# A change to a kernel

A Trainium2 kernel in raw Bass for eight cores. Each change is traced through the code before it is run; then its result is given, and at the end why.

## The inputs

From the reference program:

~~~python
D_MODEL = 1024
BATCH = 32
SEQ = 256
DEPTH = 2
DEC_BATCH = 2
DEC_SEQ = 1024
PAST_LEN = 256
GRID_W = 64
ROPE_THETA = 10000.0
EPS = 1e-6
NEG_INF = -1e30
Q_BLOCK = 128
CONV_CH = D_MODEL // 2
CONV_WIDTH = 31
DIFF_HEADS = 4
DIFF_SUB_DIM = 64
DIFF_V_DIM = 2 * DIFF_SUB_DIM
DIFF_WIDTH = DIFF_HEADS * DIFF_V_DIM
HEAD_DIM = 64
GQA_HEADS = D_MODEL // HEAD_DIM
GQA_KV_HEADS = 4
GQA_GROUP = GQA_HEADS // GQA_KV_HEADS
WINDOW = 128
FFN_HIDDEN = -(-8 * D_MODEL // (3 * 256)) * 256
N_MOD = 6
def setup_inputs(seed: int = 0) -> dict:
    key = jax.random.key(seed)
    ks = iter(jax.random.split(key, 40))
    def nrm(shape, scale):
        return jax.random.normal(next(ks), shape, jnp.float32) * scale
    D = D_MODEL
    s = D ** -0.5
    return {
        'x_prompt': nrm((BATCH, SEQ, D), 1.0),
        'x_sample': nrm((DEC_BATCH, DEC_SEQ, D), 1.0),
        'cache_k0': nrm((DEC_BATCH, PAST_LEN, DIFF_HEADS, 2, DIFF_SUB_DIM), 1.0),
        'cache_v0': nrm((DEC_BATCH, PAST_LEN, DIFF_HEADS, DIFF_V_DIM), 1.0),
        'cache_k1': nrm((DEC_BATCH, PAST_LEN, GQA_KV_HEADS, HEAD_DIM), 1.0),
        'cache_v1': nrm((DEC_BATCH, PAST_LEN, GQA_KV_HEADS, HEAD_DIM), 1.0),
        'c': nrm((DEC_BATCH, D), 1.0),
        'c_ctx': nrm((D,), 1.0),
        'l0_mod_w': nrm((D, N_MOD * D), 0.3 * s),
        'l0_mod_b': nrm((N_MOD * D,), 0.02),
        'l0_norm_g': 1.0 + nrm((4, D), 0.02),
        'l0_w_in': nrm((D, 2 * CONV_CH + 3 * DIFF_WIDTH), s),
        'l0_conv_w': nrm((CONV_WIDTH, 1, CONV_CH), CONV_WIDTH ** -0.5),
        'l0_conv_b': nrm((CONV_CH,), 0.02),
        'l0_conv_ln_g': 1.0 + nrm((CONV_CH,), 0.02),
        'l0_conv_ln_b': nrm((CONV_CH,), 0.02),
        'l0_lambda': nrm((4, DIFF_SUB_DIM), 0.1),
        'l0_subln_g': 1.0 + nrm((DIFF_V_DIM,), 0.02),
        'l0_w_out': nrm((CONV_CH + DIFF_WIDTH, D), (CONV_CH + DIFF_WIDTH) ** -0.5),
        'l0_w_gu': nrm((D, 2 * FFN_HIDDEN), s),
        'l0_w_down': nrm((FFN_HIDDEN, D), FFN_HIDDEN ** -0.5),
        'l1_mod_w': nrm((D, N_MOD * D), 0.3 * s),
        'l1_mod_b': nrm((N_MOD * D,), 0.02),
        'l1_norm_g': 1.0 + nrm((4, D), 0.02),
        'l1_w_qkv': nrm((D, (GQA_HEADS + 2 * GQA_KV_HEADS) * HEAD_DIM), s),
        'l1_sink': nrm((GQA_HEADS,), 0.5),
        'l1_w_out': nrm((GQA_HEADS * HEAD_DIM, D), (GQA_HEADS * HEAD_DIM) ** -0.5),
        'l1_w_gu': nrm((D, 2 * FFN_HIDDEN), s),
        'l1_w_down': nrm((FFN_HIDDEN, D), FFN_HIDDEN ** -0.5),
    }
~~~

## The kernel

This version passes the check below. Parts that the changes do not touch are left out, as marked.

~~~python
import math
from contextlib import ExitStack
from itertools import chain
import numpy as np
import concourse.bass as bass
import concourse.mybir as mybir
from concourse.bass_utils import run_bass_kernel_spmd
F32 = mybir.dt.float32
BF16 = mybir.dt.bfloat16
AF = mybir.ActivationFunctionType
ALU = mybir.AluOpType
AX = mybir.AxisListType
D = 1024
FF = 2816
JC = 22
# ... lines 16 to 18 left out
JH = 11
RING = 12288
# ... lines 21 to 28 left out
    def mark(self, *events):
        self.n += 1
        self._note(events)
        return self.h, 1
# ... lines 33 to 50 left out
    def take(self, key, at=None):
# ... lines 52 to 61 left out
    def then_inc(self, h, n):
        return self
# ... lines 64 to 71 left out
    def wait_ge(self, h, value):
        if value > self.seen.get(h, 0):
            self.seen[h] = value
            self.e.wait_ge(h, value)
def pull(filler, n):
    for _ in range(n):
        next(filler, None)
def build_program():
# ... lines 80 to 89 left out
    def ready(ev):
        return EV[ev] if counted else (None, 0)
# ... lines 92 to 109 left out
    wq1_d = din("w_q1", [2, 128, 4096])
    wkv1_d = din("w_kv1", [2, 128, 2048])
    wout_d = [din("w_out0", [2, 128, 4096]), din("w_out1", [2, 128, 4096])]
    wgu_d = [din("w_gu0", [JC, 128, 2048]), din("w_gu1", [JC, 128, 2048])]
    wdn_d = [din("w_down0", [2, 8, 128, JH * 128]), din("w_down1", [2, 8, 128, JH * 128])]
# ... lines 115 to 130 left out
    v1_d = dout("v1", [1024, 256])
    def sb(name, shape, dt):
        return stack.enter_context(nc.sbuf_tensor("s_" + name, list(shape), dt))
    xT = sb("x", [128, 3, 8, 512], F32)
    hT = sb("h", [128, 3, 8, 512], BF16)
    M = sb("m", [128, 3, 8, 512], F32)
    R1 = sb("r1", [128, 16928], BF16)
    ring = sb("ring", [128, RING], BF16)
    sqr = sb("sqr", [128, 4, 512], BF16)
# ... lines 140 to 146 stand in the diff
    perm_t = sb("permb", [128, 128], BF16)
    condT_t = sb("condT", [128, 16], F32)
    sc_t = sb("sc", [128, 16], BF16)
# ... lines 150 to 163 left out
    def r1(a, n):
        return R1[:, a:a + n]
# ... lines 166 to 178 left out
    v1 = [r1(g * 6176 + 5120, 1056).rearrange("p (t k e) -> p t k e", t=4, k=4) for g in range(2)]
# ... lines 180 to 182 left out
    mask1_t = r1(15424, 768)
    rope1 = [msf[:, 2592:3104], msf[:, 3104:3616]]
    hTT = msb[:, 0:4096].rearrange("p (c t) -> p c t", c=8)
# ... lines 186 to 196 stand in the diff
    DVE_DONE = signal("dve_done")
    FIRST = signal("first_landed")
# ... lines 199 to 207 left out
    PS = Rotation([b[:, :] for b in banks])
    SQ = Rotation([sqr[:, i, :] for i in range(4)])
# ... lines 210 to 216 stand in the diff
    PP0 = Rotation([msb[:, 4096 + i * 512:4608 + i * 512] for i in range(4)])
    OD = Rotation([msf[:, 3072:3584]])
    XB0 = Rotation([msb[:, 7168 + i * 512:7680 + i * 512] for i in range(2)])
# ... lines 220 to 225 left out
    def span(l, g):
        return (128, 256) if l == 1 and g == 2 else (0, 512)
    PIECES = []
    PLACE = {}
# ... lines 230 to 236 stand in the diff
                if PLACE[PIECES[j][0]][1] < start + n and start < PLACE[PIECES[j][0]][1] + PLACE[PIECES[j][0]][2]]
        BEFORE.append(over + ([i - NSEM] if i >= NSEM else []))
        PLACE[tag] = (i, start, n)
        PIECES.append((tag, n, src))
# ... lines 241 to 269 stand in the diff
        return ring[:, start:start + n].rearrange("p (a b) -> p a b", b=b)
    DGRP = [(0, 8), (8, 16), (16, 24), (24, 31)]
    HALO = [(0, 15, 0), (15, 30, 527)]
    ALL = (0, 1, 2, 3, 4, 5, 6, 7)
    NORM_UNITS = 22
    def pe_program(e):
        w = Waiter(e)
        turn = {}
        def piece(tag, b):
            w.wait_ge(*ready(("landed", tag)))
            return wview(tag, b)
        def bank(key, pool):
            turn[pool] = turn.get(pool, -1) + 1
            ap, old = PS.take(key, pool[turn[pool] % len(pool)])
            w.wait_ge(*freed(old))
            return ap
        def sum_part(key, c, W, pool):
            bk = bank((key, "sum"), pool) if c == 0 else PS[(key, "sum")]
            w.wait_ge(*ready((key, "sq", c)))
            ev = [("free", (key, "sq", c))] + ([(key, "sum")] if c == 7 else [])
            e.matmul(bk[:, 0:W], ones_t[:, :], SQ[(key, "sq", c)][:, 0:W], start=c == 0, stop=c == 7).then_inc(*PE_DONE.mark(*ev))
        def h_proj(out, key, wv, c0, hn, h, s0, W, *last):
            for k in range(8):
                w.wait_ge(*ready((hn, "h", k)))
                m = e.matmul(out, wv[:, k, c0:c0 + 128], h[:, k, s0:s0 + W], start=k == 0, stop=k == 7)
            m.then_inc(*PE_DONE.mark(key, *last))
        def v_proj(out, key, wv, c0, n, hn, h, t0, *last):
            for k in range(8):
                w.wait_ge(*ready((hn, "h", k)))
                m = e.matmul(out, h[:, k, t0:t0 + 128], wv[:, k, c0:c0 + n], start=k == 0, stop=k == 7)
            m.then_inc(*PE_DONE.mark(key, *last))
        def mod_piece(l, i, pool):
            wv = piece(("mod", l, i), 512)
            bk = bank(("mod", l, i), pool)
            w.wait_ge(*ready("sc"))
            for fc in range(4):
                for k in range(8):
                    m = e.matmul(bk[:, fc * 2:fc * 2 + 2], wv[:, k, fc * 128:(fc + 1) * 128], sc_t[:, 2 * k:2 * k + 2], start=k == 0, stop=k == 7)
            m.then_inc(*PE_DONE.mark(("used", ("mod", l, i)), ("mod", l, i)))
        def swap(key, W, XB, pool):
# ... lines 310 to 312 left out
            e.matmul(b2[:, 0:W], perm_t[:, :], XB[(key, "xb")][:, 0:W], start=True, stop=True).then_inc(*PE_DONE.mark((key, "swap"), ("free", (key, "xb"))))
        def turned(key, pool):
            bt = bank((key, "T"), pool)
            w.wait_ge(*ready("tables"))
            w.wait_ge(*ready((key, "o")))
            ob = OB[(key, "o")]
            for qt in range(2):
                m = e.matmul(bt[:, qt * 128:(qt + 1) * 128], ob[:, qt * 128:(qt + 1) * 128], ident_t[:, :], start=True, stop=True)
            m.then_inc(*PE_DONE.mark((key, "T"), ("free", (key, "o"))))
        def ln_sums(g, pool):
            for what in ("lnx", "lnq"):
                bk = bank((what, g, "sum"), pool)
                for c in range(4):
                    w.wait_ge(*ready((what, g, c)))
                    ev = [("free", (what, g, c))] + ([(what, g, "sum")] if c == 3 else [])
                    e.matmul(bk, ones_t[:, :], SQ[(what, g, c)], start=c == 0, stop=c == 3).then_inc(*PE_DONE.mark(*ev))
# ... lines 329 to 334 left out
        def norms(post, pre, g, W, pool):
            for u in range(NORM_UNITS):
                if 3 <= u <= 10:
                    sum_part(pre, u - 3, W, pool)
                yield
        def mixed_out(l, g, pool, sums_pool):
# ... lines 341 to 375 stand in the diff
            for c in range(8):
                down(l, 1, g, c)
                if c >= 2:
                    sum_part(key, c - 2, W, (7,))
                yield
            for c in (6, 7):
                sum_part(key, c, W, (7,))
# ... lines 383 to 387 left out
        def glu0(i, g):
            tag = ("in", 0, i)
            wv = piece(tag, 512)
            for cc in range(2):
# ... lines 392 to 394 left out
                bg = bank(("g", 0, g, c), ALL)
# ... lines 396 to 402 left out
        for n, what in ((2, "q"), (3, "k")):
            wv = piece(("in", 0, n), 512)
# ... lines 405 to 408 left out
        wv = piece(("in", 0, 4), 512)
# ... lines 410 to 466 left out
        wv = piece(("in", 2, 3), 512)
# ... lines 468 to 476 left out
        wv = piece(("in", 2, 4), 512)
# ... lines 478 to 491 left out
        wv = piece(("in", 2, 2), 512)
# ... lines 493 to 498 left out
        out_a, out_b = mixed_out(0, 0, (0, 1, 2, 3, 4, 5), (7,)), mixed_out(0, 1, (0, 1, 2, 3, 4, 5), (6,))
# ... lines 500 to 513 left out
        def s0_taps():
            for c in range(4):
                bk = bank(("conv", 2, c), (3,))
                w.wait_ge(*ready(("zm", c)))
                for gi in range(4):
# ... lines 519 to 521 left out
                    for j in range(j0, j1):
                        m = e.matmul(bk, DIAG[("diag", i)][:, j - j0, :], zS[:, c, j:j + 512], start=j == 0, stop=j == 30)
                        if j == j1 - 1:
                            m.then_inc(*PE_DONE.mark(("free", ("diag", i)), *([("conv", 2, c)] if gi == 3 else [])))
                        yield
        def s0_out(u):
# ... lines 528 to 532 left out
            for qt in range(2):
                ok = ("O", 2, n, qt)
                bo = bank(ok, (4 + qt,)) if r == 0 else PS[ok]
# ... lines 536 to 541 left out
                if r == 9 and qt == 0:
                    m.then_inc(*PE_DONE.mark(ok))
            m.then_inc(*PE_DONE.mark(("free", pk), *([("O", 2, n, 1)] if r == 9 else [])))
        taps = s0_taps()
        na = norms(("m", 0, 0), ("b", 0, 0), 0, 512, (7,))
        nb = norms(("m", 0, 1), ("b", 0, 1), 1, 512, (7,))
        pull(na, 1)
        pull(nb, 1)
        both = chain(na, nb)
        s0_scores(0)
        s0_scores(1)
# ... lines 553 to 558 stand in the diff
            if r == 6 and u >= 10:
                turned(("O", 2, u // 10 - 1), (6,))
            s0_out(u)
        pull(both, 2 * NORM_UNITS)
        ln_sums(2, (0, 1, 2))
        turned(("O", 2, 7), (6,))
# ... lines 565 to 630 stand in the diff
                k0 = s * 256 + t * 128
                m = e.matmul(bs[:, t * 256:(t + 1) * 256], k1[g][pr, c // 4, k0:k0 + 128], q1[g][pr, c, s * 256:(s + 1) * 256], start=True, stop=True)
            m.then_inc(*PE_DONE.mark(("S", 1, g, i)))
        def out1(g, i):
# ... lines 635 to 641 stand in the diff
            for qt in range(2):
                o = bo[:, (hp * 2 + qt) * 65:(hp * 2 + qt) * 65 + 65]
# ... lines 644 to 647 left out
            m.then_inc(*PE_DONE.mark(("free", pk), *([ok] if hp == 1 else [])))
        def attn1(g):
            scores1(g, 0)
            scores1(g, 1)
            for i in range(32):
# ... lines 653 to 662 stand in the diff
            pr = slice(hp * 64, (hp + 1) * 64)
# ... lines 664 to 666 left out
            for k2 in range(3):
                bs = bank(("S", 1, 2, i, k2), (0, 1, 2))
                for (kt, b0, q0, n) in S1_TILES[k2]:
                    m = e.matmul(bs[:, b0:b0 + n], k1[2][pr, c // 4, kt * 128:(kt + 1) * 128], q1[2][pr, c, q0:q0 + n], start=True, stop=True)
                m.then_inc(*PE_DONE.mark(("S", 1, 2, i, k2)))
        def out_s1(i):
            c, hp = divmod(i, 2)
            ok = ("O", 1, 2, c)
            bo = bank(ok, (3,)) if hp == 0 else PS[ok]
            w.wait_ge(*ready(("vones1", 2)))
# ... lines 677 to 684 left out
            m.then_inc(*PE_DONE.mark(*[("free", ("P", 1, 2, i, k2)) for k2 in range(3)], *([ok] if hp == 1 else [])))
        def attn_s1():
            scores_s(0)
            for i in range(16):
                if i + 1 < 16:
                    scores_s(i + 1)
                yield
                if i % 2 == 1 and i >= 3:
# ... lines 693 to 717 stand in the diff
            pull(nb, 1 if i >= 11 else 0)
        pull(na, NORM_UNITS)
# ... lines 720 to 745 left out
        da, db, ds = down_last(1, 0), down_last(1, 1), down_last(1, 2)
# ... lines 747 to 753 left out
    def act_program(e):
        w = Waiter(e)
        def square(key, c, W, src, ev):
            buf, old = SQ.take((key, "sq", c))
            w.wait_ge(*freed(old))
            w.wait_ge(*ready(ev))
            e.activation(out=buf[:, 0:W], in_=src, func=AF.Square, bias=0.0, scale=1.0).then_inc(*ACT_DONE.mark((key, "sq", c)))
# ... lines 761 to 774 left out
        def copy_out(out, src, ev, *marks):
            w.wait_ge(*ready(ev))
            e.activation(out=out, in_=src, func=AF.Copy, bias=0.0, scale=1.0).then_inc(*ACT_DONE.mark(*marks, ("free", ev)))
# ... lines 778 to 839 left out
        def norms(post, pre, g, W):
            kind, l = pre[0], pre[1]
            x0, Wx = (0, 512) if kind == "a" else span(l, g)
# ... lines 843 to 852 left out
        def mixed_out(l, g):
            x0, W = span(l, g)
            key = ("m", l, g)
            for c in range(8):
                if l == 1 and g < 2:
# ... lines 858 to 863 stand in the diff
                if c:
                    square(key, c - 1, W, M[:, g, c - 1, 0:W], (key, "M", c - 1))
# ... lines 866 to 868 left out
        def gate_up(l, j, g):
            x0, W = span(l, g)
            key = ("gate", l, g, j)
            t, old = TA.take(key + ("silu",))
            w.wait_ge(*freed(old))
            w.wait_ge(*ready(key))
            e.activation(out=t[:, 0:W], in_=PS[key][:, 0:W], func=AF.Silu, bias=0.0, scale=1.0).then_inc(*ACT_DONE.mark(key + ("silu",), ("free", key)))
# ... lines 876 to 881 stand in the diff
            for c in range(8):
                if c:
                    square(key, c - 1, W, M[:, g, c - 1, 0:W], ("F1", l, g, c - 1))
                yield
            square(key, 7, W, M[:, g, 7, 0:W], ("F1", l, g, 7))
# ... lines 887 to 956 left out
        out_a, out_b = mixed_out(0, 0), mixed_out(0, 1)
# ... lines 958 to 962 left out
        na = norms(("m", 0, 0), ("b", 0, 0), 0, 512)
        nb = norms(("m", 0, 1), ("b", 0, 1), 1, 512)
# ... lines 965 to 986 left out
        ln_silu(2)
# ... lines 988 to 1023 stand in the diff
                key = ("q", 1, g, i)
# ... lines 1025 to 1029 left out
            for i in range(2):
# ... lines 1031 to 1035 left out
                yield
            for t in range(4):
                key = ("v", 1, g, t)
# ... lines 1039 to 1045 stand in the diff
            expo(("S", 1, g, 1), ("P", 1, g, 1), PP1, 512)
            for i in range(32):
                if i + 2 < 32:
                    expo(("S", 1, g, i + 2), ("P", 1, g, i + 2), PP1, 512)
                yield
# ... lines 1051 to 1053 left out
        def attn_s1():
            exp_s(0)
            for i in range(16):
# ... lines 1057 to 1081 stand in the diff
            pull(nb, 1 if i >= 11 else 0)
        pull(na, NORM_UNITS)
# ... lines 1084 to 1109 left out
        da, db, ds = down_last(1, 0), down_last(1, 1), down_last(1, 2)
# ... lines 1111 to 1120 left out
    def dve_program(e):
# ... lines 1122 to 1135 left out
        def mod_piece(l, i):
            w.wait_ge(*ready(("mod", l, i)))
            w.wait_ge(*ready(("modb", l)))
            e.tensor_tensor(mpar[l][:, i * 8:i * 8 + 8], PS[("mod", l, i)][:, 0:8], modb_t[:, i * 8:i * 8 + 8], ALU.add).then_inc(*DVE_DONE.mark(("mraw", l, i), ("free", ("mod", l, i))))
# ... lines 1140 to 1150 left out
        def keep(key, out, src):
            w.wait_ge(*ready(key + ("staged",)))
            e.tensor_copy(out, src).then_inc(*DVE_DONE.mark(key + ("kept",)))
# ... lines 1154 to 1236 left out
        def ln_scaled(g):
            for c in range(4):
# ... lines 1239 to 1242 left out
                e.tensor_tensor(u, M[:, g, c, :], RS[(("ln", g), "rstd")], ALU.mult).then_inc(*DVE_DONE.mark(("u", g, c), *([("free", (("ln", g), "rstd"))] if c == 3 else [])))
# ... lines 1244 to 1250 left out
        def norms(post, pre, g, W):
            kind, l = pre[0], pre[1]
            x0, Wx = (0, 512) if kind == "a" else span(l, g)
# ... lines 1254 to 1260 left out
        def mixed_out():
            for c in range(8):
                yield
        def gate_up(l, j, g):
            x0, W = span(l, g)
# ... lines 1266 to 1279 stand in the diff
            e.memset(R1[:, g * 8464:g * 8464 + 2288], 0.0).then_inc(*DVE_DONE.mark("zpad"))
            e.memset(vP[g][:, :, :, 128:130], 1.0).then_inc(*DVE_DONE.mark("vones0"))
# ... lines 1282 to 1293 left out
        e.tensor_tensor(t1[:, 0:64], lam_v[:, 0:64], lam_v[:, 64:128], ALU.mult).then_inc(*DVE_DONE.mark())
        e.tensor_tensor(t1[:, 64:128], lam_v[:, 128:192], lam_v[:, 192:256], ALU.mult).then_inc(*DVE_DONE.mark("lamprod"))
# ... lines 1296 to 1301 left out
        e.tensor_scalar(lamw[:, 5:6], lamw[:, 4:5], -LAM_INIT0, None, ALU.add).then_inc(*DVE_DONE.mark())
        e.tensor_scalar(lamw[:, 6:7], subg_t[:, 0:1], 1.0 - LAM_INIT0, None, ALU.mult).then_inc(*DVE_DONE.mark("lam"))
# ... lines 1304 to 1341 left out
        for c in range(4):
# ... lines 1343 to 1348 left out
            e.tensor_tensor(zS[:, c, :], zS[:, c, :], valid_t, ALU.mult).then_inc(*DVE_DONE.mark(("zm", c)))
# ... lines 1350 to 1353 left out
        out_a, out_b = mixed_out(), mixed_out()
        pull(out_a, 9)
        pull(out_b, 9)
        na = norms(("m", 0, 0), ("b", 0, 0), 0, 512)
        nb = norms(("m", 0, 1), ("b", 0, 1), 1, 512)
        pull(na, 1)
        pull(nb, 1)
        both = chain(na, nb)
        for u in range(80):
# ... lines 1363 to 1373 stand in the diff
        ln_stats(2)
        ln_scaled(2)
# ... lines 1376 to 1413 stand in the diff
                key, i = items[n]
                if n < 8:
# ... lines 1416 to 1426 left out
            for t in range(4):
                if g == 2:
# ... lines 1429 to 1435 stand in the diff
            heads_in(("O", 1, g, n), hT[:, g, c, s * 256:(s + 1) * 256], *([("mix", 1, g, c)] if s == 1 or g == 2 else []))
        def attn1(g):
            for i in range(32):
# ... lines 1439 to 1448 stand in the diff
                w.wait_ge(*ready(pk))
                e.tensor_tensor(PP1[pk][:, 0:384], PP1[pk][:, 0:384], mask1_t[:, k2 * 384:(k2 + 1) * 384], ALU.mult).then_inc(*DVE_DONE.mark(pk + ("masked",)))
        def attn_s1():
            w.wait_ge(*ready(("ctx", 1)))
            mask_s(0)
            for i in range(16):
# ... lines 1455 to 1458 left out
                if i % 2 == 1:
                    if n:
# ... lines 1461 to 1489 stand in the diff
            pull(nb, 1 if i >= 11 else 0)
        pull(na, NORM_UNITS)
# ... lines 1492 to 1514 left out
        da, db, ds = down_last(1, 0), down_last(1, 1), down_last(1, 2)
# ... lines 1516 to 1526 left out
    def pool_program(e):
        w = Waiter(e)
        for i, (tag, n, src) in enumerate(PIECES):
# ... lines 1530 to 1534 left out
            if tag == ("in", 2, 1):
                w.wait_ge(*ready("attended0"))
                e.dma_start(out=kS[:, :, 1024:1280], in_=ck0T_d.rearrange("p (c t) -> p c t", c=4)).then_inc(*CTX_IN[0].mark16())
# ... lines 1538 to 1544 stand in the diff
                for t in range(2):
                    e.dma_start(out=v1[2][:, 4 + t, :, 0:64], in_=cv1_d[t * 128:(t + 1) * 128, :].rearrange("p (k e) -> p k e", k=4)).then_inc(*CTX_IN[1].mark16(("ctx", 1)))
            for j in BEFORE[i]:
                w.wait_ge(*ready(("used", PIECES[j][0])))
            start = PLACE[tag][1]
            e.dma_start(out=ring[:, start:start + n], in_=src).then_inc(*LANDED[i % NSEM].mark16(("landed", tag)))
    def sp_program(e):
# ... lines 1552 to 1554 left out
        def store(key, l, g, what, out, src):
            w.wait_ge(*ready(key + ("staged",)))
            e.dma_start(out=out, in_=src).then_inc(*KV_OUT[2 * g + (1 if what == "v" else 0)].mark16(("stored", l, g, what)))
        def store_y(g, ycol):
            x0, W = span(1, g)
            for c in range(8):
                w.wait_ge(*ready(("x", ("f", 1, g), c)))
                e.dma_start(out=yT_d[c * 128:(c + 1) * 128, ycol:ycol + W], in_=xT[:, g, c, x0:x0 + W]).then_inc(*Y_OUT[g].mark16(("y", g)))
# ... lines 1563 to 1577 left out
        for g in range(2):
            w.wait_ge(*ready(("stored", 0, g, "v")))
            w.wait_ge(*ready(("v", 0, g, 3, "kept")))
        for g in range(2):
            e.dma_start(out=M[:, g, 4:8, :], in_=xt_d[:, g * 2048:(g + 1) * 2048].rearrange("p (c t) -> p c t", c=4)).then_inc(*X_IN[3].mark16(("xin", 3)))
        w.wait_ge(*ready(("aT", "t", 7)))
        for i in range(4):
            e.dma_start(out=rope0[i // 2][i % 2], in_=rope_d[i]).then_inc(*ROPE_IN[0].mark16(("rope", 0)))
# ... lines 1586 to 1588 left out
        def stores1(g):
# ... lines 1590 to 1596 stand in the diff
            e.dma_start(out=rope1[i], in_=rope_d[i]).then_inc(*ROPE_IN[1].mark16(("rope", 1)))
        stores1(1)
        store_y(0, 0)
        store_y(1, 512)
        store_y(2, 1024)
        for s in KV_OUT + Y_OUT:
# ... lines 1603 to 1611 left out
    with nc.Block() as block:
        @block.tensor
        def _(e):
            pe_program(e)
        @block.scalar
        def _(e):
            act_program(e)
        @block.vector
        def _(e):
            dve_program(e)
        @block.gpsimd
        def _(e):
            pool_program(e)
        @block.sync
        def _(e):
# ... lines 1627 to 1632 left out
    half = q // 32
# ... lines 1634 to 1758 left out
~~~

## The check

Each version is built for the chip and then run in the instruction-level simulator with its race detector on. The run must end, and the outputs must be finite and agree with the reference within bounds. A version can fail by a data race, a semaphore race, a deadlock, NaN or inf, wrong values, a read of memory that it has not written, or a refusal by the build. The simulator fills memory that was never written with NaN and refuses most reads of bytes that still belong to an earlier tile. The race detector takes semaphore waits and drains, with what follows from them, as order. Queue order serves between TensorE's matmuls and transposes, except in the row-tile case below; on another engine it does not order a compute instruction's write after an earlier compute instruction's read, whatever the distance. It also counts as data races, when nothing orders them, two engines on one PSUM bank and 32-partition quadrant, reads included; two matmuls from different row tiles of one tiling mode into one bank and quadrant; and two Pool instructions in which different Q7 cores both read or both write the same 16 partitions, the cores being counted from each operand's start partition. A wait on an engine's compute instruction covers its earlier compute instructions. Most reads of SBUF or PSUM bytes last written under another tensor's name are refused, padding included.

## Change 1, to the kernel above

~~~diff
--- before.py
+++ after.py
@@ -140,7 +140,7 @@
     rstd_t = sb("rstd", [128, 2, 512], F32)
     tact_t = sb("tact", [128, 3, 512], F32)
     tdve_t = sb("tdve", [128, 4, 512], F32)
-    ob_t = sb("ob", [128, 2, 256], BF16)
+    ob_t = sb("ob", [128, 3, 256], BF16)
     diag_t = sb("diag", [128, 2, 8, 128], BF16)
     ones_t = sb("ones", [128, 128], BF16)
     ident_t = sb("identb", [128, 128], BF16)
@@ -186,11 +186,15 @@
     rope0 = [[M[:, 1, 4, :], M[:, 1, 5, :]], [M[:, 1, 6, :], M[:, 1, 7, :]]]
     def lam_t():
         return M[:, 2, 0, 0:256]
+    def v_staged(g, t):
+        return M[:, g, 2 + t // 2, (t % 2) * 256:(t % 2) * 256 + 256]
     def xtt(c):
         return M[:, c // 4, 4 + c % 4, :]
-    def hid(j, g, W):
-        a = (j % JH) * 1536 + g * 512
-        return R1[:, a:a + W]
+    def hid(l, j, g, W):
+        i = j % JH
+        if l == 0 and g == 2:
+            return r1(15424 + i * 512, 512) if i < 2 else M[:, 1, 3 + (i - 1) // 2 if i < 10 else 3, :].bitcast(BF16)[:, (i % 2) * 512:(i % 2) * 512 + 512]
+        return r1(i * 1536 + g * 512, W)
     banks = [stack.enter_context(nc.psum_tensor("ps%d" % i, [128, 512], F32)) for i in range(8)]
     PE_DONE = signal("pe_done")
     ACT_DONE = signal("act_done")
@@ -210,7 +214,7 @@
     RS = Rotation([rstd_t[:, i, :] for i in range(2)])
     TA = Rotation([tact_t[:, i, :] for i in range(3)])
     TD = Rotation([tdve_t[:, i, :] for i in range(4)])
-    OB = Rotation([ob_t[:, i, :] for i in range(2)])
+    OB = Rotation([ob_t[:, i, :] for i in range(3)])
     DEN = Rotation([den_t[:, i, :] for i in range(4)])
     SS = Rotation([ss_t[:, i, :] for i in range(4)])
     DIAG = Rotation([diag_t[:, i, :, :] for i in range(2)])
@@ -230,7 +234,7 @@
     BEFORE = []
     def plan(tag, n, src):
         start = (PLACE[PIECES[-1][0]][1] + PLACE[PIECES[-1][0]][2]) if PIECES else 0
-        if start + n > RING or (tag[0] == "dn" and tag[2:] == (1, 0)):
+        if start + n > RING or (tag[0] == "dn" and tag[2:] == (1, 0, 0)):
             start = 0
         i = len(PIECES)
         over = [j for j in range(max(0, i - 16), i)
@@ -241,29 +245,43 @@
     def plan_mod(l, i0, i1):
         for i in range(i0, i1):
             plan(("mod", l, i), 4096, modw_d[l][i])
+    def plan_gu(l, j0, j1, p):
+        for j in range(j0, j1):
+            plan(("gu", l, j, p), 2048, wgu_d[l][j])
+    def plan_dn(l, half, p):
+        for c in range(8):
+            plan(("dn", l, half, c, p), JH * 128, wdn_d[l][half][c])
     def plan_ffn(l):
         for half in range(2):
-            for j in range(half * JH, half * JH + JH):
-                plan(("gu", l, j), 2048, wgu_d[l][j])
-                if l == 0 and half == 1:
-                    plan_mod(1, j - JH, j - JH + (2 if j == JC - 1 else 1))
-            for c in range(8):
-                plan(("dn", l, half, c), JH * 128, wdn_d[l][half][c])
+            plan_gu(l, half * JH, half * JH + JH, 0)
+            plan_dn(l, half, 0)
+    def plan_qkv(p):
+        for i in range(2):
+            plan(("q", 1, i, p), 4096, wq1_d[i])
+        for i in range(2):
+            plan(("kv", 1, i, p), 2048, wkv1_d[i])
+    def plan_out(l, p):
+        for i in range(2):
+            plan(("out", l, i, p), 4096, wout_d[l][i])
     plan_mod(0, 0, 4)
     for what in range(5):
         plan(("in", 0, what), 4096, win_d[what])
     plan_mod(0, 4, 12)
     for what in (3, 4, 0, 1, 2):
         plan(("in", 2, what), 4096, win_d[what])
-    for i in range(2):
-        plan(("out", 0, i), 4096, wout_d[0][i])
+    plan_out(0, 0)
+    plan_mod(1, 0, 12)
+    plan_out(0, 1)
     plan_ffn(0)
-    for i in range(2):
-        plan(("q", 1, i), 4096, wq1_d[i])
-    for i in range(2):
-        plan(("kv", 1, i), 2048, wkv1_d[i])
-    for i in range(2):
-        plan(("out", 1, i), 4096, wout_d[1][i])
+    plan_gu(0, 0, 2, 1)
+    plan_qkv(0)
+    plan_gu(0, 2, JH, 1)
+    plan_dn(0, 0, 1)
+    plan_gu(0, JH, JC, 1)
+    plan_dn(0, 1, 1)
+    plan_out(1, 0)
+    plan_qkv(1)
+    plan_out(1, 1)
     plan_ffn(1)
     def wview(tag, b):
         _, start, n = PLACE[tag]
@@ -341,35 +359,59 @@
             x0, W = span(l, g)
             key = ("m", l, g)
             for c in range(8):
-                tag = ("out", l, c // 4)
+                tag = ("out", l, c // 4, 1 if g > 1 - l else 0)
                 wv = piece(tag, 512)
                 bk = bank(("out", l, g, c), pool)
                 for k in range(8):
                     w.wait_ge(*ready(("mix", l, g, k)))
                     m = e.matmul(bk[:, 0:W], wv[:, k, (c % 4) * 128:(c % 4 + 1) * 128], hT[:, g, k, 0:W], start=k == 0, stop=k == 7)
-                m.then_inc(*PE_DONE.mark(("out", l, g, c), *([("used", tag)] if g == 2 and c % 4 == 3 else [])))
+                m.then_inc(*PE_DONE.mark(("out", l, g, c), *([("used", tag)] if g in (1 - l, 2) and c % 4 == 3 else [])))
                 if c >= 2:
                     sum_part(key, c - 2, W, sums_pool)
                 yield
             for c in (6, 7):
                 sum_part(key, c, W, sums_pool)
+        def passes(l, g):
+            return (1, 2) if l == 0 and g == 2 else (0, 1) if l == 0 else (0, 2)
+        def gate(l, j, g, pool):
+            x0, W = span(l, g)
+            wv = piece(("gu", l, j, passes(l, g)[0]), 256)
+            bg = bank(("gate", l, g, j), pool)
+            h_proj(bg[:, 0:W], ("gate", l, g, j), wv, 0, ("b", l, g), hT[:, g], 0, W)
+        def up(l, j, g, pool):
+            x0, W = span(l, g)
+            p, last = passes(l, g)
+            tag = ("gu", l, j, p)
+            bu = bank(("up", l, g, j), pool)
+            h_proj(bu[:, 0:W], ("up", l, g, j), wview(tag, 256), 128, ("b", l, g), hT[:, g], 0, W, *([("used", tag)] if g == last else []))
         def gate_up(l, j, g):
+            gate(l, j, g, (0, 1, 2, 3, 4, 5))
+            up(l, j, g, (0, 1, 2, 3, 4, 5))
+        def down(l, half, g, c, pool=(0, 1, 2, 3, 4, 5)):
             x0, W = span(l, g)
-            tag = ("gu", l, j)
-            wv = piece(tag, 256)
-            bg = bank(("gate", l, g, j), (0, 1, 2, 3, 4, 5))
-            h_proj(bg[:, 0:W], ("gate", l, g, j), wv, 0, ("b", l, g), hT[:, g], 0, W)
-            bu = bank(("up", l, g, j), (0, 1, 2, 3, 4, 5))
-            h_proj(bu[:, 0:W], ("up", l, g, j), wv, 128, ("b", l, g), hT[:, g], 0, W, *([("used", tag)] if g == 2 else []))
-        def down(l, half, g, c):
-            x0, W = span(l, g)
-            tag = ("dn", l, half, c)
+            p, last = passes(l, g)
+            tag = ("dn", l, half, c, p)
             wv = piece(tag, 128)
-            bk = bank(("dn", l, half, g, c), (0, 1, 2, 3, 4, 5))
+            bk = bank(("dn", l, half, g, c), pool)
             for j in range(JH):
                 w.wait_ge(*ready(("hid", l, g, half * JH + j)))
-                m = e.matmul(bk[:, 0:W], wv[:, j, :], hid(j, g, W), start=j == 0, stop=j == JH - 1)
-            m.then_inc(*PE_DONE.mark(("dn", l, half, g, c), *([("used", tag)] if g == 2 else [])))
+                m = e.matmul(bk[:, 0:W], wv[:, j, :], hid(l, j, g, W), start=j == 0, stop=j == JH - 1)
+            m.then_inc(*PE_DONE.mark(("dn", l, half, g, c), *([("used", tag)] if g == last else [])))
+        def ffn_window():
+            for half in range(2):
+                for j in range(half * JH, half * JH + JH):
+                    pool = (0, 1, 2, 3, 4, 5) if j < 2 else (5, 6, 7)
+                    gate(0, j, 2, pool)
+                    yield
+                    up(0, j, 2, pool)
+                    yield
+                for c in range(8):
+                    down(0, half, 2, c, (5, 6))
+                    if half == 1 and c >= 2:
+                        sum_part(("f", 0, 2), c - 2, 512, (7,))
+                    yield
+            for c in (6, 7):
+                sum_part(("f", 0, 2), c, 512, (7,))
         def down_last(l, g):
             x0, W = span(l, g)
             key = ("f", l, g)
@@ -553,6 +595,8 @@
         for u in range(80):
             if u + 2 < 80:
                 s0_scores(u + 2)
+            if u % 6 == 2 and u < 72:
+                mod_piece(1, u // 6, (6,))
             r = u % 10
             pull(taps, 6 if r == 0 else 2 if r <= 5 and (u // 10) % 2 == 0 else 2 if r <= 4 else 1 if r == 5 else 0)
             pull(both, 1)
@@ -565,66 +609,58 @@
         out_s = mixed_out(0, 2, (0, 1, 2, 3, 4, 5), (7,))
         pull(out_s, 8)
         ns = norms(("m", 0, 2), ("b", 0, 2), 2, 512, (6,))
-        for j in range(5):
+        for j in range(JH):
             for g in range(2):
                 gate_up(0, j, g)
                 pull(out_s, 1)
-                pull(ns, 0 if j + g == 0 else 3)
-        pull(ns, NORM_UNITS)
-        for j in range(5):
-            gate_up(0, j, 2)
-        for j in range(5, JH):
-            for g in range(3):
-                gate_up(0, j, g)
-        for c in range(8):
-            for g in range(3):
+                pull(ns, 0 if j + g == 0 else 2 if j < 3 else 1)
+        for c in range(8):
+            for g in range(2):
                 down(0, 0, g, c)
         for j in range(JH, JC):
-            for g in range(3):
+            for g in range(2):
                 gate_up(0, j, g)
-            mod_piece(1, j - JH, (6,))
-        mod_piece(1, 11, (6,))
-        da, db, ds = down_last(0, 0), down_last(0, 1), down_last(0, 2)
+        da, db, fs = down_last(0, 0), down_last(0, 1), ffn_window()
         na = norms(("f", 0, 0), ("a", 1, 0), 0, 512, (6,))
         nb = norms(("f", 0, 1), ("a", 1, 1), 1, 512, (6,))
         pull(da, 8)
         for c in range(8):
             pull(db, 1)
             pull(da, 1)
-            pull(na, 2 if c == 7 else 1)
-        for c in range(8):
-            pull(ds, 1)
+            pull(na, 2)
+        for c in range(4):
+            pull(fs, 1)
             pull(db, 1)
-            pull(na, 2 if c < 7 else NORM_UNITS)
-            pull(nb, 1 if c == 1 or c >= 6 else 0)
+            pull(na, 2)
+            pull(nb, 1)
         def proj1(g, pool):
-            hn, h = ("a", 1, g), hT[:, g]
+            hn, h, p = ("a", 1, g), hT[:, g], g // 2
             x0, W = span(1, g)
             for i in range(8):
-                wv = piece(("q", 1, i // 4), 512)
+                wv = piece(("q", 1, i // 4, p), 512)
                 bk = bank(("q", 1, g, i), pool)
-                h_proj(bk[:, 0:W], ("q", 1, g, i), wv, (i % 4) * 128, hn, h, x0, W, *([("used", ("q", 1, i // 4))] if g == 2 and i % 4 == 3 else []))
+                h_proj(bk[:, 0:W], ("q", 1, g, i), wv, (i % 4) * 128, hn, h, x0, W, *([("used", ("q", 1, i // 4, p))] if g and i % 4 == 3 else []))
                 if g == 2 and i:
                     swap(("q", 1, 2, i - 1), 256, XB1, pool)
                 yield
-            wv = piece(("kv", 1, 0), 256)
+            wv = piece(("kv", 1, 0, p), 256)
             for i in range(2):
                 bk = bank(("k", 1, g, i), pool)
-                h_proj(bk, ("k", 1, g, i), wv, i * 128, hn, h, 0, 512, *([("used", ("kv", 1, 0))] if g == 2 and i == 1 else []))
+                h_proj(bk, ("k", 1, g, i), wv, i * 128, hn, h, 0, 512, *([("used", ("kv", 1, 0, p))] if g and i == 1 else []))
                 if g == 2:
                     swap(("q", 1, 2, 7) if i == 0 else ("k", 1, 2, 0), 256 if i == 0 else 512, XB1, pool)
                 yield
-            wv = piece(("kv", 1, 1), 256)
+            wv = piece(("kv", 1, 1, p), 256)
             for t in range(4):
                 if g == 2 and t == 0:
                     swap(("k", 1, 2, 1), 512, XB1, pool)
                 bk = bank(("v", 1, g, t), pool)
-                v_proj(bk[:, 0:256], ("v", 1, g, t), wv, 0, 256, hn, h, t * 128, *([("used", ("kv", 1, 1))] if g == 2 and t == 3 else []))
+                v_proj(bk[:, 0:256], ("v", 1, g, t), wv, 0, 256, hn, h, t * 128, *([("used", ("kv", 1, 1, p))] if g and t == 3 else []))
                 yield
         def scores1(g, i):
             s, (c, hp) = i // 16, divmod(i % 16, 2)
             pr = slice(hp * 64, (hp + 1) * 64)
-            bs = bank(("S", 1, g, i), (0, 1, 2))
+            bs = bank(("S", 1, g, i), (0, 1))
             w.wait_ge(*ready(("q", 1, g, c, "kept")))
             w.wait_ge(*ready(("k", 1, g, c // 4, "kept")))
             for t in range(2):
@@ -635,7 +671,7 @@
             s, (c, hp) = i // 16, divmod(i % 16, 2)
             n = i // 2
             ok = ("O", 1, g, n)
-            bo = bank(ok, (3,)) if hp == 0 else PS[ok]
+            bo = bank(ok, (2, 3)) if hp == 0 else PS[ok]
             pk = ("P", 1, g, i)
             w.wait_ge(*ready(pk))
             w.wait_ge(*ready(("vones1", g)))
@@ -653,10 +689,11 @@
                 if i + 2 < 32:
                     scores1(g, i + 2)
                 yield
-                if i % 2 == 1 and i >= 3:
-                    turned(("O", 1, g, i // 2 - 1), (4,))
+                if i % 2 == 1 and i >= 5:
+                    turned(("O", 1, g, i // 2 - 2), (4,))
                 out1(g, i)
-            turned(("O", 1, g, 15), (4,))
+            for n in (14, 15):
+                turned(("O", 1, g, n), (4,))
         S1_TILES = [[(0, 0, 0, 128), (1, 128, 0, 256)], [(2, 0, 0, 256), (3, 256, 128, 128)], [(4, 0, 0, 256), (5, 256, 0, 256)]]
         def scores_s(i):
             c, hp = divmod(i, 2)
@@ -693,25 +730,28 @@
                     turned(("O", 1, 2, i // 2 - 1), (4,))
                 out_s1(i)
             turned(("O", 1, 2, 7), (4,))
-        pa = proj1(0, (0, 1, 2, 3, 4, 5))
+        pa, pb, ps = proj1(0, (0, 1, 2, 3, 4, 5)), proj1(1, (0, 1, 2, 3, 4, 5)), proj1(2, (5, 6, 7))
         for u in range(14):
             pull(pa, 1)
-            pull(ds, 1)
-            pull(nb, 1 if u < 7 else 2)
+            pull(nb, 1 + u % 2)
         pull(nb, NORM_UNITS)
-        pb, ps = proj1(1, (5,)), proj1(2, (5, 6, 7))
+        pull(pb, 14)
+        out_a, out_b, out_s = mixed_out(1, 0, (5,), (7,)), mixed_out(1, 1, (5,), (7,)), mixed_out(1, 2, (0, 1, 2, 3, 4, 5), (7,))
+        for i, _ in enumerate(attn1(0)):
+            pull(fs, 1 + i % 2)
         ns = norms(("f", 0, 2), ("a", 1, 2), 2, 512, (6,))
-        for i, _ in enumerate(attn1(0)):
-            pull(ns, 1)
-            pull(pb, i % 2)
-        out_a, out_b, out_s = mixed_out(1, 0, (5,), (7,)), mixed_out(1, 1, (5,), (7,)), mixed_out(1, 2, (0, 1, 2, 3, 4, 5), (7,))
         na = norms(("m", 1, 0), ("b", 1, 0), 0, 512, (6,))
         nb = norms(("m", 1, 1), ("b", 1, 1), 1, 512, (6,))
+        for i, _ in enumerate(attn1(1)):
+            if i < 9:
+                pull(fs, 1)
+            elif i < 20:
+                pull(ns, 2)
+                pull(out_a, 1)
+            else:
+                pull(ps, 1)
         ns = norms(("m", 1, 2), ("b", 1, 2), 2, 256, (6,))
-        fill = chain(ps, out_a)
-        for i, _ in enumerate(attn1(1)):
-            pull(fill, 1)
-            pull(na, 1 if i >= 25 else 0)
+        pull(ps, 14)
         for i, _ in enumerate(attn_s1()):
             pull(out_b, 1)
             pull(na, 2)
@@ -858,6 +898,8 @@
                     w.wait_ge(*ready(("stored", 1, g, "v")))
                     w.wait_ge(*ready(("stored", 1, g, "k")))
                     w.wait_ge(*ready(("v", 1, g, 3, "kept")))
+                if l == 1 and g == 1:
+                    w.wait_ge(*ready(("dn", 0, 1, 2, 7)))
                 if l == 0 and g == 1:
                     w.wait_ge(*ready(("qS", 3, "roped")))
                 copy_out(M[:, g, c, 0:W], PS[("out", l, g, c)][:, 0:W], ("out", l, g, c), (key, "M", c))
@@ -876,6 +918,19 @@
         def down(l, g, c):
             x0, W = span(l, g)
             copy_out(M[:, g, c, 0:W], PS[("dn", l, 0, g, c)][:, 0:W], ("dn", l, 0, g, c), ("F0", l, g, c))
+        def ffn_window():
+            for half in range(2):
+                for j in range(half * JH, half * JH + JH):
+                    gate_up(0, j, 2)
+                    yield
+                    yield
+                for c in range(8):
+                    if half == 0:
+                        down(0, 2, c)
+                    elif c:
+                        square(("f", 0, 2), c - 1, 512, M[:, 2, c - 1, :], ("F1", 0, 2, c - 1))
+                    yield
+            square(("f", 0, 2), 7, 512, M[:, 2, 7, :], ("F1", 0, 2, 7))
         def down_last(l, g):
             x0, W = span(l, g)
             key = ("f", l, g)
@@ -988,36 +1043,30 @@
         out_s = mixed_out(0, 2)
         pull(out_s, 8)
         ns = norms(("m", 0, 2), ("b", 0, 2), 2, 512)
-        for j in range(5):
+        for j in range(JH):
             for g in range(2):
                 gate_up(0, j, g)
                 pull(out_s, 1)
-                pull(ns, 0 if j + g == 0 else 3)
-        pull(ns, NORM_UNITS)
-        for j in range(5):
-            gate_up(0, j, 2)
-        for j in range(5, JH):
-            for g in range(3):
-                gate_up(0, j, g)
-        for c in range(8):
-            for g in range(3):
+                pull(ns, 0 if j + g == 0 else 2 if j < 3 else 1)
+        for c in range(8):
+            for g in range(2):
                 down(0, g, c)
         for j in range(JH, JC):
-            for g in range(3):
+            for g in range(2):
                 gate_up(0, j, g)
-        da, db, ds = down_last(0, 0), down_last(0, 1), down_last(0, 2)
+        da, db, fs = down_last(0, 0), down_last(0, 1), ffn_window()
         na = norms(("f", 0, 0), ("a", 1, 0), 0, 512)
         nb = norms(("f", 0, 1), ("a", 1, 1), 1, 512)
         pull(da, 8)
         for c in range(8):
             pull(db, 1)
             pull(da, 1)
-            pull(na, 2 if c == 7 else 1)
-        for c in range(8):
-            pull(ds, 1)
+            pull(na, 2)
+        for c in range(4):
+            pull(fs, 1)
             pull(db, 1)
-            pull(na, 2 if c < 7 else NORM_UNITS)
-            pull(nb, 1 if c == 1 or c >= 6 else 0)
+            pull(na, 2)
+            pull(nb, 1)
         def proj1(g):
             W = span(1, g)[1]
             for i in range(8):
@@ -1039,7 +1088,7 @@
                 if g == 2:
                     copy_out(v1[2][:, t, :, 0:64], PS[key][:, 0:256].rearrange("p (k e) -> p k e", k=4), key, key + ("kept",))
                 else:
-                    copy_out(M[:, g, 2 + t, 0:256], PS[key][:, 0:256], key, key + ("staged",))
+                    copy_out(v_staged(g, t), PS[key][:, 0:256], key, key + ("staged",))
                 yield
         def attn1(g):
             expo(("S", 1, g, 0), ("P", 1, g, 0), PP1, 512)
@@ -1057,25 +1106,28 @@
                 if i + 1 < 16:
                     exp_s(i + 1)
                 yield
-        pa = proj1(0)
+        pa, pb, ps = proj1(0), proj1(1), proj1(2)
         for u in range(14):
             pull(pa, 1)
-            pull(ds, 1)
-            pull(nb, 1 if u < 7 else 2)
+            pull(nb, 1 + u % 2)
         pull(nb, NORM_UNITS)
-        pb, ps = proj1(1), proj1(2)
+        pull(pb, 14)
+        out_a, out_b, out_s = mixed_out(1, 0), mixed_out(1, 1), mixed_out(1, 2)
+        for i, _ in enumerate(attn1(0)):
+            pull(fs, 1 + i % 2)
         ns = norms(("f", 0, 2), ("a", 1, 2), 2, 512)
-        for i, _ in enumerate(attn1(0)):
-            pull(ns, 1)
-            pull(pb, i % 2)
-        out_a, out_b, out_s = mixed_out(1, 0), mixed_out(1, 1), mixed_out(1, 2)
         na = norms(("m", 1, 0), ("b", 1, 0), 0, 512)
         nb = norms(("m", 1, 1), ("b", 1, 1), 1, 512)
+        for i, _ in enumerate(attn1(1)):
+            if i < 9:
+                pull(fs, 1)
+            elif i < 20:
+                pull(ns, 2)
+                pull(out_a, 1)
+            else:
+                pull(ps, 1)
         ns = norms(("m", 1, 2), ("b", 1, 2), 2, 256)
-        fill = chain(ps, out_a)
-        for i, _ in enumerate(attn1(1)):
-            pull(fill, 1)
-            pull(na, 1 if i >= 25 else 0)
+        pull(ps, 14)
         for i, _ in enumerate(attn_s1()):
             pull(out_b, 1)
             pull(na, 2)
@@ -1266,14 +1318,26 @@
             ku, ks = ("up", l, g, j), ("gate", l, g, j, "silu")
             w.wait_ge(*ready(ku))
             w.wait_ge(*ready(ks))
-            e.tensor_tensor(hid(j, g, W), TA[ks][:, 0:W], PS[ku][:, 0:W], ALU.mult).then_inc(*DVE_DONE.mark(("hid", l, g, j), ("free", ku), ("free", ks)))
+            e.tensor_tensor(hid(l, j, g, W), TA[ks][:, 0:W], PS[ku][:, 0:W], ALU.mult).then_inc(*DVE_DONE.mark(("hid", l, g, j), ("free", ku), ("free", ks)))
+        def halves(l, g, c):
+            x0, W = span(l, g)
+            key = ("dn", l, 1, g, c)
+            w.wait_ge(*ready(key))
+            w.wait_ge(*ready(("F0", l, g, c)))
+            e.tensor_tensor(M[:, g, c, 0:W], M[:, g, c, 0:W], PS[key][:, 0:W], ALU.add).then_inc(*DVE_DONE.mark(("F1", l, g, c), ("free", key)))
+        def ffn_window():
+            for half in range(2):
+                for j in range(half * JH, half * JH + JH):
+                    yield
+                    gate_up(0, j, 2)
+                    yield
+                for c in range(8):
+                    if half == 1:
+                        halves(0, 2, c)
+                    yield
         def down_last(l, g):
-            x0, W = span(l, g)
             for c in range(8):
-                key = ("dn", l, 1, g, c)
-                w.wait_ge(*ready(key))
-                w.wait_ge(*ready(("F0", l, g, c)))
-                e.tensor_tensor(M[:, g, c, 0:W], M[:, g, c, 0:W], PS[key][:, 0:W], ALU.add).then_inc(*DVE_DONE.mark(("F1", l, g, c), ("free", key)))
+                halves(l, g, c)
                 yield
         e.memset(ones_t[:, :], 1.0).then_inc(*DVE_DONE.mark("ones"))
         for g in range(2):
@@ -1363,11 +1427,16 @@
             n, r = divmod(u, 10)
             if r == 0 and n:
                 heads_apart(("O", 2, n - 1), [("O", 2, n - 1, 0), ("O", 2, n - 1, 1)])
+            if u % 6 == 2 and u < 72:
+                mod_piece(1, u // 6)
+                if u // 6 == 3:
+                    mod_end(1, 0)
             pull(both, 1)
             if r == 4 and n:
                 heads_normed(("O", 2, n - 1))
             if r in (4, 8) and n < 7:
                 diag(18 + 2 * n + r // 8)
+        mod_end(1, 1)
         pull(both, 2 * NORM_UNITS)
         heads_apart(("O", 2, 7), [("O", 2, 7, 0), ("O", 2, 7, 1)])
         heads_normed(("O", 2, 7))
@@ -1376,38 +1445,27 @@
         out_s = mixed_out()
         pull(out_s, 8)
         ns = norms(("m", 0, 2), ("b", 0, 2), 2, 512)
-        for j in range(5):
+        for j in range(JH):
             for g in range(2):
                 gate_up(0, j, g)
                 pull(out_s, 1)
-                pull(ns, 0 if j + g == 0 else 3)
-        pull(ns, NORM_UNITS)
-        for j in range(5):
-            gate_up(0, j, 2)
-        for j in range(5, JH):
-            for g in range(3):
+                pull(ns, 0 if j + g == 0 else 2 if j < 3 else 1)
+        for j in range(JH, JC):
+            for g in range(2):
                 gate_up(0, j, g)
-        for j in range(JH, JC):
-            for g in range(3):
-                gate_up(0, j, g)
-            mod_piece(1, j - JH)
-            if j == JH + 4:
-                mod_end(1, 0)
-        mod_piece(1, 11)
-        mod_end(1, 1)
-        da, db, ds = down_last(0, 0), down_last(0, 1), down_last(0, 2)
+        da, db, fs = down_last(0, 0), down_last(0, 1), ffn_window()
         na = norms(("f", 0, 0), ("a", 1, 0), 0, 512)
         nb = norms(("f", 0, 1), ("a", 1, 1), 1, 512)
         pull(da, 8)
         for c in range(8):
             pull(db, 1)
             pull(da, 1)
-            pull(na, 2 if c == 7 else 1)
-        for c in range(8):
-            pull(ds, 1)
+            pull(na, 2)
+        for c in range(4):
+            pull(fs, 1)
             pull(db, 1)
-            pull(na, 2 if c < 7 else NORM_UNITS)
-            pull(nb, 1 if c == 1 or c >= 6 else 0)
+            pull(na, 2)
+            pull(nb, 1)
         def proj1(g):
             items = [(("q", 1, g, i), i) for i in range(8)] + [(("k", 1, g, i), i) for i in range(2)]
             def turned_by_place(n):
@@ -1429,7 +1487,7 @@
                     if t == 0:
                         turned_by_place(9)
                 else:
-                    keep(("v", 1, g, t), v1[g][:, t, :, 0:64], M[:, g, 2 + t, 0:256].rearrange("p (k e) -> p k e", k=4))
+                    keep(("v", 1, g, t), v1[g][:, t, :, 0:64], v_staged(g, t).rearrange("p (k e) -> p k e", k=4))
                 yield
         def pair_in(g, n):
             s, c = divmod(n, 8)
@@ -1439,10 +1497,11 @@
                 yield
                 n = i // 2
                 if i % 2 == 1:
-                    if n:
-                        pair_in(g, n - 1)
+                    if n >= 2:
+                        pair_in(g, n - 2)
                     heads_out(("O", 1, g, n), n % 8)
-            pair_in(g, 15)
+            for n in (14, 15):
+                pair_in(g, n)
         def mask_s(i):
             for k2 in range(2):
                 pk = ("P", 1, 2, i, k2)
@@ -1461,29 +1520,34 @@
                         pair_in(2, n - 1)
                     heads_out(("O", 1, 2, n), n)
             pair_in(2, 7)
-        pa = proj1(0)
+        pa, pb, ps = proj1(0), proj1(1), proj1(2)
         for g in range(2):
             e.memset(v1[g][:, :, :, 64:66], 1.0).then_inc(*DVE_DONE.mark(("vones1", g)))
         for u in range(14):
             pull(pa, 1)
-            pull(ds, 1)
-            pull(nb, 1 if u < 7 else 2)
+            pull(nb, 1 + u % 2)
         pull(nb, NORM_UNITS)
-        pb, ps = proj1(1), proj1(2)
+        pull(pb, 14)
+        out_a, out_b, out_s = mixed_out(), mixed_out(), mixed_out()
+        w.wait_ge(*ready(("stored", 1, 1, "v")))
+        for i, _ in enumerate(attn1(0)):
+            pull(fs, 1 + i % 2)
         ns = norms(("f", 0, 2), ("a", 1, 2), 2, 512)
-        for i, _ in enumerate(attn1(0)):
-            pull(ns, 1)
-            pull(pb, i % 2)
-        e.memset(v1[2][:, :, :, 64:66], 1.0).then_inc(*DVE_DONE.mark(("vones1", 2)))
-        w.wait_ge(*ready(("rope", 1)))
-        out_a, out_b, out_s = mixed_out(), mixed_out(), mixed_out()
         na = norms(("m", 1, 0), ("b", 1, 0), 0, 512)
         nb = norms(("m", 1, 1), ("b", 1, 1), 1, 512)
+        for i, _ in enumerate(attn1(1)):
+            if i < 9:
+                pull(fs, 1)
+            elif i < 20:
+                if i == 16:
+                    e.memset(v1[2][:, :, :, 64:66], 1.0).then_inc(*DVE_DONE.mark(("vones1", 2)))
+                    w.wait_ge(*ready(("rope", 1)))
+                pull(ns, 2)
+                pull(out_a, 1)
+            else:
+                pull(ps, 1)
         ns = norms(("m", 1, 2), ("b", 1, 2), 2, 256)
-        fill = chain(ps, out_a)
-        for i, _ in enumerate(attn1(1)):
-            pull(fill, 1)
-            pull(na, 1 if i >= 25 else 0)
+        pull(ps, 14)
         for i, _ in enumerate(attn_s1()):
             pull(out_b, 1)
             pull(na, 2)
@@ -1538,7 +1602,7 @@
                 for t in range(2):
                     e.dma_start(out=vS[:, 8 + t, :, 0:128], in_=cv0_d[t * 128:(t + 1) * 128, :].rearrange("p (h e) -> p h e", h=4)).then_inc(*CTX_IN[0].mark16())
                 e.dma_start(out=valid_t, in_=valid_d[:, :]).then_inc(*CTX_IN[0].mark16(("ctx", 0)))
-            if tag == ("out", 1, 0):
+            if tag == ("out", 1, 0, 1):
                 w.wait_ge(*ready(("x", ("f", 0, 2), 7)))
                 e.dma_start(out=mask1_t, in_=mask1_d[:, :]).then_inc(*CTX_IN[1].mark16())
                 e.dma_start(out=k1[2][:, :, 512:768], in_=ck1T_d.rearrange("p (c t) -> p c t", c=2)).then_inc(*CTX_IN[1].mark16())
@@ -1590,7 +1654,7 @@
             for i in range(2):
                 store(("k", 1, g, i), 1, g, "k", k1T_d[i * 128:(i + 1) * 128, g * 512:(g + 1) * 512], M[:, g, i, :])
             for t in range(4):
-                store(("v", 1, g, t), 1, g, "v", v1_d[(g * 4 + t) * 128:(g * 4 + t + 1) * 128, :], M[:, g, 2 + t, 0:256])
+                store(("v", 1, g, t), 1, g, "v", v1_d[(g * 4 + t) * 128:(g * 4 + t + 1) * 128, :], v_staged(g, t))
         stores1(0)
         w.wait_ge(*ready(("x", ("f", 0, 2), 7)))
         for i in range(2):
~~~

### Trace

1. Hunks in order.
 - `ob_t` goes from 2 to 3 slots (+512 bytes per partition), and `OB` rotates over 3.
 - `v_staged(g, t)` is new and packs layer-1 v staging into `M[:, g, 2..3]`.
 - `hid` gains `l`. For `l == 0 and g == 2` it uses R1 from 15424, or bf16 views of `M[:, 1, ...]`.
 - The ring plan gets pass numbers. Some weights load twice, and mod pieces of layer 1 move ahead of the FFN.
 - PE: `mixed_out`, `gate`, `up` and `down` choose a pass tag. `ffn_window` is new, with pools (0..5), (5,6,7) and (5,6), and sums on bank 7.
 - PE: `mod_piece(1, ·)` moves into the `u` loop on bank 6. The FFN of g=2 moves into `attn1`.
 - PE: `scores1` uses banks (0,1), `out1` uses (2,3), and `turned` lags by two.
 - ACT: matching `ffn_window`, and a new wait on `("dn", 0, 1, 2, 7)` before M of group 1 is rewritten.
 - DVE: `halves`, `ffn_window`, moved mod work, a wait on `("stored", 1, 1, "v")`, and a moved memset and rope wait.
 - Pool and SP: the `("out", 1, 0, 1)` tag and `v_staged` as store source.

2. `ob_t`: 256 bf16 values are 512 bytes per partition. This growth is small. Slot users still take a slot through `OB` and its freed events, so the third slot only loosens reuse.

3. `v_staged`, by number: t=0 gives slot 2 columns 0:256, t=1 slot 2 columns 256:512, t=2 slot 3 columns 0:256, t=3 slot 3 columns 256:512. The four are disjoint. The ACT copy, the DVE `keep` and the SP store all use the same function, and k staging stays in slots 0 and 1. This closes.

4. `hid(0, j, 2, 512)` with i = j % 11, from `3 + (i - 1) // 2 if i < 10 else 3` and `(i % 2) * 512`. Python parses the index as `(3 + (i - 1) // 2) if i < 10 else 3`.
 - i=0: R1 15424:15936. i=1: R1 15936:16448.
 - i=2: slot 3, half 0.
 - i=3: slot 4, half 1. i=4: slot 4, half 0.
 - i=5: slot 5, half 1. i=6: slot 5, half 0.
 - i=7: slot 6, half 1. i=8: slot 6, half 0.
 - i=9: slot 7, half 1.
 - i=10: slot 3, half 0.
 So i=2 and i=10 have the same bytes, `M[:, 1, 3, :]` as bf16 columns 0:512.

5. Does anything read hid 2 before hid 10 replaces it? The reader is `down(0, half, 2, c, (5, 6))`, which runs after all eleven `gate`/`up` pairs of the half. It multiplies `wv[:, j, :]` by `hid(l, j, g, W)` for j=0..10, for each of eight c. The j=2 matmul needs hid 2's value, but DVE writes hid 10's product over it in the same half. After that, hid 2 exists nowhere.

6. Is the j=2 read of c=0 ordered against that overwrite? In `attn1(0)`, `pull(fs, 1 + i % 2)` follows four earlier pulls. Up 10 is pull 22 in all, the 18th in the loop, issued at i=11. Down c=0 is the 19th, at i=12.
 DVE writes hid 10 after `ready(ku)` (PE up 10) and `ready(ks)` (ACT silu 10). That places the write after up 10 and says nothing about the later down.
 PE's side of the down: `w.wait_ge(*ready(("hid", l, g, half * JH + j)))` waits for hid 0, then 1, then 2. The wait for hid 10 comes only before j=10, eight matmuls after the j=2 read.

7. Could the bank wait order it? Pool (5,6,7) serves j=2..10, 18 takes: up 9 is take 15 on bank 5, gate 10 is take 16 on bank 6, up 10 is take 17 on bank 7. The first take of pool (5,6) is bank 5, whose old key is up 9, freed by DVE's hid 9. Hid 10 is the next `ffn_window` write and is not covered.

8. Could waits of `attn1` between up 10 and down c=0 cover it? They are:
 - `turned` of n=3: needs `heads_out` of n=3 (DVE i=7) and bank 4 released by T of n=2 (`pair_in`, DVE i=9).
 - `out1(0, 11)`: needs P 11 from ACT. Its bank was taken at i=10 after O of n=3 was freed.
 - `scores1(0, 14)`: needs bank 0 or 1 freed by ACT's exponent of S 12.
 DVE does hid 10 at its own i=11, after all of those. None covers it, so the PE read and the DVE write of the same SBUF bytes are unordered in both directions.

9. R1 slots i=0 and 1 overlap the old hid of j=21: g=0 at 15360:15872 and g=1 at 15872:16384. Are those still being read? `db` has yielded eight times before `fs` starts, so `down(0, 1, 1, 7)` is already issued on PE. DVE's write waits for up 0 of g=2, a later PE instruction, and a wait on an engine's compute instruction covers its earlier compute instructions. This closes.

10. Slot 3 at hid 2 also held `v_staged(1, 2)` and `v_staged(1, 3)`. DVE waits `("stored", 1, 1, "v")` before `attn1(0)`, and its own `keep` reads came before. Hid 2 is the sixth pull, inside that loop, so the store side closes.

11. Second half: hid 13 goes to slot 3 again after the downs of half 0. Its write waits for up 13, which follows those matmuls on PE, so that reuse is ordered. The clash of i=2 with i=10 then repeats with hid 13 and hid 21.

12. Later `mixed_out(1, 1)` copies into M of group 1. ACT now waits `("dn", 0, 1, 2, 7)`, the last reader of those hid bytes on PE. This closes.

13. `scores1` on two banks: each take waits for its own old key. ACT runs exponent i+2 before its fs pull, and PE issues `scores1(g, i + 2)` at the same place. This shows no cycle in the printed lines. The norm units' inner lines are left out.

14. Weighing: the shared slot of i=2 and i=10 is certain, since it is a fixed index. It gives an unordered PE read against a DVE write on every schedule, which a race detector reports at the c=0 down of the first half. It also leaves c=1..7 multiplying hid 10 in place of hid 2, so finite wrong values would follow if the run went on. The race is met first. The forecast is a data race in SBUF, with wrong values behind it.

Verdict before the run: it fails with a data race (chance of passing: 3 in 100).

### Result

The version deadlocked.

~~~text
DeadlockException: Deadlock detected!
simulate(): machine quiescent with 5 timeline(s) still parked — deadlock:
  Core 0: DVE waits for SP, SP waits for DVE.
  Core 0: DVE is stuck at I-11925 (EventSemaphore, just before kernel.py:1321): kv3_stored (Sem130) is 64 and must be >= 128. SP I-13324 (DMACopy, kernel.py:1621) would add 16, but comes 8 instructions after I-13316, where SP is stuck; 3 more instructions would add to it.
  Core 0: SP is stuck at I-13316 (EventSemaphore, just before kernel.py:1661): dve_done (Sem102) is 590 and must be >= 720. DVE I-11928 (TensorTensor, kernel.py:1321) would add 1, but comes 3 instructions after I-11925, where DVE is stuck; 484 more instructions would add to it.
  Core 0: PL is stuck at I-13092 (EventSemaphore, just before kernel.py:1614): pe_done (Sem100) is 741 and must be >= 743. PE I-4861 (Matmult, kernel.py:312) would add 1, but comes 8 instructions after I-4853, where PE is stuck; 590 more instructions would add to it.
  Core 0: ACT is stuck at I-9890 (EventSemaphore, just before kernel.py:917): pe_done (Sem100) is 741 and must be >= 742. PE I-4861 (Matmult, kernel.py:312) would add 1, but comes 8 instructions after I-4853, where PE is stuck; 590 more instructions would add to it.
  Core 0: PE is stuck at I-4853 (EventSemaphore, just before kernel.py:312): dve_done (Sem102) is 590 and must be >= 591. DVE I-11928 (TensorTensor, kernel.py:1321) would add 1, but comes 3 instructions after I-11925, where DVE is stuck; 484 more instructions would add to it.
~~~

## Trying a fix

DVE waits for `kv3_stored` 128 with 64 present. That is the change's wait for `("stored", 1, 1, "v")` before `attn1(0)`; four layer-0 stores gave 64. The other four are in `stores1(1)`, behind SP's wait for `("x", ("f", 0, 2), 7)`, count 720, which DVE marks only in `attn1(1)`. Hence the cycle; PE, ACT and Pool trail it through the missing hid 2, count 591. The repair must let the stores go once staged. Dropping the DVE wait would expose slot 3 to hid 2, so SP's order is what moves. Trace steps 4 to 8 found a second fault, hid 2 and hid 10 sharing bytes. Also, DVE's `keep` reads of slot 3 precede hid 2 by queue order only, so the `kept` event is waited for.

~~~diff
--- before.py
+++ after.py
@@ -194,5 +194,5 @@
         i = j % JH
         if l == 0 and g == 2:
-            return r1(15424 + i * 512, 512) if i < 2 else M[:, 1, 3 + (i - 1) // 2 if i < 10 else 3, :].bitcast(BF16)[:, (i % 2) * 512:(i % 2) * 512 + 512]
+            return r1(15424 + i * 512, 512) if i < 2 else M[:, 1, 3 + (i - 1) // 2, :].bitcast(BF16)[:, (i % 2) * 512:(i % 2) * 512 + 512]
         return r1(i * 1536 + g * 512, W)
     banks = [stack.enter_context(nc.psum_tensor("ps%d" % i, [128, 512], F32)) for i in range(8)]
@@ -1531,4 +1531,5 @@
         out_a, out_b, out_s = mixed_out(), mixed_out(), mixed_out()
         w.wait_ge(*ready(("stored", 1, 1, "v")))
+        w.wait_ge(*ready(("v", 1, 1, 3, "kept")))
         for i, _ in enumerate(attn1(0)):
             pull(fs, 1 + i % 2)
@@ -1657,8 +1658,8 @@
                 store(("v", 1, g, t), 1, g, "v", v1_d[(g * 4 + t) * 128:(g * 4 + t + 1) * 128, :], v_staged(g, t))
         stores1(0)
+        stores1(1)
         w.wait_ge(*ready(("x", ("f", 0, 2), 7)))
         for i in range(2):
             e.dma_start(out=rope1[i], in_=rope_d[i]).then_inc(*ROPE_IN[1].mark16(("rope", 1)))
-        stores1(1)
         store_y(0, 0)
         store_y(1, 512)
~~~

`pull(pb, 14)` precedes the DVE wait on ACT and DVE, so `stores1(1)` can finish and the cycle is gone. Store totals per semaphore stay the same. Without the conditional, hid 10 takes slot 7, half 0, and hid 2 to 10 have nine separate places. The `kept` wait names an earlier DVE instruction, so it can be met. The remaining risk is left-out users of these bytes, and a further race in the new interleaving that the deadlock hid. Chance of passing: 77 in 100.

The patched version deadlocked.

~~~text
DeadlockException: Deadlock detected!
simulate(): machine quiescent with 5 timeline(s) still parked — deadlock:
  Core 0: ACT waits for PE, PE waits for ACT.
  Core 0: ACT is stuck at I-10148 (EventSemaphore, just before kernel.py:827): pe_done (Sem100) is 950 and must be >= 951. PE I-5946 (Matmult, kernel.py:312) would add 1, but comes 8 instructions after I-5938, where PE is stuck; 381 more instructions would add to it.
  Core 0: PE is stuck at I-5938 (EventSemaphore, just before kernel.py:312): act_done (Sem101) is 804 and must be >= 833. ACT I-10149 (Activation, kernel.py:827) would add 1, but comes 1 instruction after I-10148, where ACT is stuck; 280 more instructions would add to it.
[cut]
~~~

### A second try, on top of the first

The first fault is gone; a deadlock it hid now shows. PE is stuck on an ACT count, 833, which lies far beyond ACT's 804, and ACT waits for the projection's own mark, 951. The change runs `out_a` at i=9 to 19 of `attn1(1)` and `ps` from i=20, where the old `fill` ran `ps` first. `out_a` leaves its sum on bank 7, which only `na` consumes, and `na` is first pulled in `attn_s1`. `proj1(2, (5, 6, 7))` follows 40 takes of that pool, so its second take is bank 7. ACT's projection code is left out, so line 827 likely waits for that one. One `na` unit must come before `ps` on all three engines. A two-bank pool would change how swaps share banks.

~~~diff
--- before.py
+++ after.py
@@ -750,4 +750,5 @@
                 pull(out_a, 1)
             else:
+                pull(na, 1 if i == 20 else 0)
                 pull(ps, 1)
         ns = norms(("m", 1, 2), ("b", 1, 2), 2, 256, (6,))
@@ -1126,4 +1127,5 @@
                 pull(out_a, 1)
             else:
+                pull(na, 1 if i == 20 else 0)
                 pull(ps, 1)
         ns = norms(("m", 1, 2), ("b", 1, 2), 2, 256)
@@ -1547,4 +1549,5 @@
                 pull(out_a, 1)
             else:
+                pull(na, 1 if i == 20 else 0)
                 pull(ps, 1)
         ns = norms(("m", 1, 2), ("b", 1, 2), 2, 256)
~~~

`out_a` ends with its ninth pull, at i=17, so its sum is complete at i=20. In layer 0 one unit of `nb` precedes `mod_piece` on bank 6, which got past that bank in both runs, so one unit likely frees the sum. The other 21 units of `na` still end at i=10 of `attn_s1`, before `nb`. `ns` has used its 22 units and should hold no `RS` slot. A later race in the left-out lines remains the main risk. Chance of passing: 72 in 100.

The patched version passed the check.

The run confirms that both cycles are gone; it was not run on a chip. The patch cures them and keeps the change's plan, with one `na` unit earlier. "One `na` unit must come before `ps`" is too strong: it need only precede the bank 7 take, at i=21. PE's wait was on an ACT count, so it is ACT's unit that matters; PE's first unit is a bare `yield`. That `na` alone consumes the sum rests on left-out lines, as does "by queue order only". No run tested the `kept` wait or the slot edit alone.

## Why change 1 failed

A wait on a store needs a storing queue whose earlier waits do not depend on work after that wait. In the earlier kernel the same SP order was safe: DVE pulled `ns` in `attn1(0)`, with no such wait before it.

The second deadlock is the same rule for a PSUM bank: whoever takes a bank waits for the consumer of its old key, so that consumer may not stand, on its own queue, behind a wait for what the taker does after the take. Before, `ps` ran ahead of `out_a`, so no sum of `out_a` was open on bank 7.

Queues run in program order, so a chip would hang too (not run); the Trainium skill's page on debugging hangs lists unsatisfiable semaphore waits as a cause.

The trace in hindsight. Step 10 went wrong. It closed with "the store side closes" and took for granted that SP could reach the store, though the SP tail was printed. It also let DVE's queue order stand for the `keep` reads of slot 3, which by itself does not order a later DVE write after them in the check. Step 13 looked for a cycle only around the score banks, and so missed both the one with SP and the one over bank 7, which `out_a` and `proj1(2, (5, 6, 7))` share.

Step 14 was false in its ranking: DVE stops before it writes j=2, so j=10 is never reached.

The fault of steps 4 to 6 is real by the code, though no run showed it: i=2 and i=10 both give slot 3, half 0. The patched version gives i=10 slot 7, half 0, and leaves i=2 where it was.

To carry over. When a change adds a wait on a store's completion, or on any other queue's work, to an engine, follow that queue from its start up to that work, and check that no earlier wait there needs, directly or through other engines, work the waiting engine does only afterwards. When it reorders users of a PSUM bank, check the same for the consumer that frees the bank.
